# A change to a kernel

A Trainium2 kernel in Tile for eight cores. Each change is traced through the code before it is run; then its result is given, and at the end why.

## The inputs

From the reference program:

~~~python
D_MODEL = 2048
BATCH = 1
SEQ = 256
DEPTH = 1
HEAD_DIM = 64
Q_BLOCK = 128
A_GROUPS = ((128, 1), (512, 4), (2048, 16))
A_HEADS_PER_GROUP = 4
A_HEADS = A_HEADS_PER_GROUP * len(A_GROUPS)
B_HEADS = 8
B_KV_HEADS = 2
B_WINDOW = 128
C_HEADS = 12
C_KV_HEADS = 2
CMP_BLOCK = 32
CMP_STRIDE = 16
CMP_HIDDEN = 256
SLC_BLOCK = 64
SLC_TOPK = 16
C_WINDOW = 512
N_BRANCHES = 3
D_FF = 5632
RMS_EPS = 1e-6
NEG_INF = -1e30
A_OUT = A_HEADS_PER_GROUP * HEAD_DIM
B_OUT = B_HEADS * HEAD_DIM
C_OUT = C_HEADS * HEAD_DIM
A_QKV_COLS = 3 * A_HEADS * HEAD_DIM
B_Q_COLS = B_HEADS * HEAD_DIM
B_KV_COLS = 2 * B_KV_HEADS * HEAD_DIM
C_Q_COLS = C_HEADS * HEAD_DIM
C_KV_COLS = 6 * C_KV_HEADS * HEAD_DIM
C_GATE_COLS = 3 * C_HEADS
GATE_COLS = N_BRANCHES * D_MODEL
IN_COLS = A_QKV_COLS + B_Q_COLS + B_KV_COLS + C_Q_COLS + C_KV_COLS + C_GATE_COLS + GATE_COLS
kernel_name = 'hybrid_dilated_sink_nsa_macaron'
_drawn_inputs = setup_float32
def setup_float32(seed: int = 0) -> dict:
    key = jax.random.key(0)
    ks = jax.random.split(key, 18)
    f32 = jnp.float32
    def dense(k, shape, fan_in):
        return jax.random.normal(k, shape, f32) * (fan_in ** -0.5)
    def gain(k, shape):
        return 1.0 + 0.05 * jax.random.normal(k, shape, f32)
    return {
        'x': jax.random.normal(ks[0], (BATCH, SEQ, D_MODEL), f32),
        'ffn1_norm': gain(ks[1], (DEPTH, D_MODEL)),
        'ffn1_w_gu': dense(ks[2], (DEPTH, D_MODEL, 2 * D_FF), D_MODEL),
        'ffn1_w_down': dense(ks[3], (DEPTH, D_FF, D_MODEL), D_FF),
        'mix_norm': gain(ks[4], (DEPTH, D_MODEL)),
        'w_in': dense(ks[5], (DEPTH, D_MODEL, IN_COLS), D_MODEL),
        'qk_gain': gain(ks[6], (DEPTH, 3, 2, HEAD_DIM)),
        'sinks': 0.5 * jax.random.normal(ks[7], (DEPTH, B_HEADS), f32),
        'cmp_pos': 0.02 * jax.random.normal(ks[8], (DEPTH, 2, CMP_BLOCK, HEAD_DIM), f32),
        'cmp_w1': dense(ks[9], (DEPTH, 2, CMP_BLOCK * HEAD_DIM, CMP_HIDDEN), CMP_BLOCK * HEAD_DIM),
        'cmp_w2': dense(ks[10], (DEPTH, 2, CMP_HIDDEN, HEAD_DIM), CMP_HIDDEN),
        'w_branch_a': dense(ks[11], (DEPTH, A_OUT, D_MODEL), A_OUT),
        'w_branch_b': dense(ks[12], (DEPTH, B_OUT, D_MODEL), B_OUT),
        'w_branch_c': dense(ks[13], (DEPTH, C_OUT, D_MODEL), C_OUT),
        'w_out': dense(ks[14], (DEPTH, D_MODEL, D_MODEL), D_MODEL),
        'ffn2_norm': gain(ks[15], (DEPTH, D_MODEL)),
        'ffn2_w_gu': dense(ks[16], (DEPTH, D_MODEL, 2 * D_FF), D_MODEL),
        'ffn2_w_down': dense(ks[17], (DEPTH, D_FF, D_MODEL), D_FF),
    }
def setup_float32(seed=0):
    import zlib
    import numpy as np
    out = dict(_drawn_inputs(seed))
    spreads = {}
    factors = {'qk_gain': 3.224, 'sinks': 33.146, 'cmp_pos': 8.0, 'ffn2_norm': 2.906}
    for name, (base, spread) in spreads.items():
        noise = np.random.default_rng([zlib.crc32(name.encode()), seed]).standard_normal(out[name].shape)
        drawn = base * np.exp(spread * noise) if base else spread * noise
        out[name] = __import__('jax').numpy.asarray(drawn.astype(out[name].dtype))
    for name, factor in factors.items():
        out[name] = (out[name] * factor).astype(out[name].dtype)
    return out
def setup_inputs():
    return {k: jnp.asarray(v).astype(jnp.bfloat16) for k, v in setup_float32(0).items()}
~~~

## The kernel

This version passes the check below. Parts that the changes do not touch are left out, as marked.

~~~python
import numpy as np
from concourse import bass, mybir
BF = mybir.dt.bfloat16
F32 = mybir.dt.float32
AF = mybir.ActivationFunctionType
OP = mybir.AluOpType
AX = mybir.AxisListType
RG = [list(range(8))]
ALL = ("core_a", "core_b", "hbm")
EPS = 1e-6
NEG = -1e30
def input_shard_spec():
# ... lines 13 to 21 left out
def _tables():
# ... lines 23 to 33 left out
    mask = np.stack([np.where(m, 0.0, NEG) for m in kinds], 1).astype(np.float32)
    mask = mask.reshape(2, 128, 5 * 256)
    cend = 16 * np.arange(15) + 31
    d = t[:, None] - cend[None, :]
    relc = np.where(d >= 0, -d, NEG).astype(np.float32)
# ... lines 39 to 46 left out
    scale = np.ones(72, np.float32)
# ... lines 48 to 58 left out
    for u in range(72):
        if u < 12:
            kind[u], scale[u], flag[u] = 0, 0.125, 1
# ... lines 62 to 67 left out
        elif u < 44:
            kind[u], scale[u], flag[u] = 2, 0.125, 1
# ... lines 70 to 75 left out
        elif u < 60:
            kind[u], scale[u], flag[u] = 4, 0.125, 1
# ... lines 78 to 86 left out
    for r in range(8):
        for i in range(9):
            u, b, h = 9 * r + i, i // 2, i % 2
            oneh[r, 7 * h + kind[u], b] = scale[u]
            fl[r, 64 * h : 64 * h + 64, b] = flag[u] / 64.0
            fv[r, 64 * h : 64 * h + 64, b] = flag[u] * EPS + (1 - flag[u])
    fl[:, :, 5:11] = fv * EPS
    fl[:, 2:4, 11] = 1.0
    hi, lo = hilo(fv.transpose(0, 2, 1) / 2048.0)
    fb = np.stack([-hi, -lo, hi, lo], 1)
    fb = np.tile(fb, (1, 8, 1, 1)).reshape(8, 32, 768)
    gbase = np.zeros((14, 128), np.float32)
    gbase[6, :64] = 1
    gbase[13, 64:] = 1
    ident = np.eye(128, dtype=np.float32)
    blk = np.zeros((128, 128), np.float32)
# ... lines 103 to 112 stand in the diff
            kids[d].append(o)
    rank = {}
    def height(o):
        if o["name"] not in rank:
            rank[o["name"]] = o["dur"] + max([HOP + height(k) for k in kids[o["name"]]], default=0.0)
# ... lines 118 to 155 stand in the diff
    b16 = ml_dtypes.bfloat16
    maskn, tokt, slt, oneh, flt, fbn, gbase, identn, blkn, augn = _tables()
    d_mask = nc.inline_tensor(maskn.astype(b16), name="t_mask")
    d_tok = nc.inline_tensor(tokt, name="t_tok")
    d_sl = nc.inline_tensor(slt, name="t_sl")
    d_oneh = nc.inline_tensor(oneh.astype(b16), name="t_oneh")
    d_fl = nc.inline_tensor(flt, name="t_fl")
    d_fb = nc.inline_tensor(fbn.astype(b16), name="t_fb")
    d_gb = nc.inline_tensor(gbase.astype(b16), name="t_gb")
    d_id = nc.inline_tensor(np.concatenate([identn, blkn], 1).astype(b16), name="t_id")
# ... lines 166 to 168 left out
    pair = pid // 2
# ... lines 170 to 172 left out
    V, S, T, G, Y = nc.vector, nc.scalar, nc.tensor, nc.gpsimd, nc.sync
    ds = bass.ds
    E = mybir.EngineType
    def after(dma, ins_):
        tc.add_manual_dep(
            dma.ins,
            ins_.ins.name,
            mybir.DependencyInfo(mybir.DependencyClass.Sync, mybir.DependencyReason.DATA),
            reason="pace of the loads",
        )
    with (
# ... lines 184 to 186 left out
        tc.psum_pool(name="acc", bufs=6) as accp,
        tc.psum_pool(name="aux", bufs=2) as auxp,
        tc.manual_schedule(engines={E.PE, E.Activation, E.SP, E.DVE}),
    ):
        def acc():
            return accp.tile([128, 2, 256], F32, name="acc", tag="acc")
        def aux(shape=(128, 512), dt=F32):
            return auxp.tile(list(shape), dt, name="aux", tag="aux")
# ... lines 195 to 200 left out
        S.dma_start(out=idb[:], in_=d_id[:, :])
        S.dma_start(out=gall[:], in_=ins["ffn1_norm"][0].rearrange("(k p) -> k p", p=128))
        for q in range(4):
            Y.dma_start(out=x_sb[:, :, q * 512 : (q + 1) * 512], in_=x_d[:, :, q * 512 : (q + 1) * 512])
        S.preload_act_table_set("silu_and_others")
        ident, blk = idb[:, 0:128], idb[:, 128:256]
        def load_gu(name, wgu):
            w = ins[name][0].rearrange("(k p) n -> p k n", p=128)
            for kc in range(8):
                ks = slice(2 * kc, 2 * kc + 2)
                if kc % 4 == 0:
                    k8 = slice(2 * kc, 2 * kc + 8)
                    Y.dma_start(out=wgu[:, k8, 704:768], in_=w[:, k8, ds(pid * 704 + (5632 + 640), 64)])
                Y.dma_start(out=wgu[:, ks, 0:704], in_=w[:, ks, ds(pid * 704, 704)])
                Y.dma_start(out=wgu[:, ks, 768:1408], in_=w[:, ks, ds(pid * 704 + 5632, 640)])
# ... lines 216 to 225 left out
        list(load_down("ffn1_w_down", wd1))
# ... lines 227 to 230 left out
        def load_wq(s, j):
            ks = slice(2 * j, 2 * j + 2)
            return Y.dma_start(out=wq[s][:, ks, 0:576], in_=win[s][:, ks, ds(pid * 576, 576)])
        def load_wcg(s):
            return Y.dma_start(out=wq[s][:, :, 576:612], in_=win[s][:, :, 4608:4644])
        def load_wg(s, b):
            return Y.dma_start(out=wg[s][:, :, b, :], in_=win[s][:, :, ds(pid * 256 + (4644 + 2048 * b), 256)])
# ... lines 238 to 240 left out
        load_wg(0, 0)
        identf = sb.tile([128, 128], F32, name="identf")
        G.dma_start(out=identf[:], in_=d_idf[:, :])
        xs_sb = sb.tile([128, 2, 256], BF, name="xs_sb")
        for s in range(2):
            G.dma_start(out=xs_sb[:, :, s * 128 : (s + 1) * 128], in_=x_d[:, :, ds(pid * 128 + 1024 * s, 128)])
        gmix = sb.tile([128, 2, 2], BF, name="gmix")
        for i, n in enumerate(("mix_norm", "ffn2_norm")):
            for s in range(2):
                G.dma_start(out=gmix[:, i, s : s + 1], in_=ins[n][0:1, ds(pid * 128 + 1024 * s, 128)].rearrange("a p -> p a"))
        qkg = ins["qk_gain"][0].rearrange("a b d -> (a b) d")
        rows = sb.tile([1, 72], BF, name="rows")
        G.dma_start(out=rows[0:1, 0:64], in_=qkg[5:6, :])
        G.dma_start(out=rows[0:1, 64:72], in_=ins["sinks"][:, :])
        posr = sb.tile([32, 128], BF, name="posr")
        G.dma_start(out=posr[:], in_=ins["cmp_pos"][0].rearrange("v (j t) d -> (v j) (t d)", t=2))
        fl = sb.tile([128, 12], F32, name="fl")
        G.dma_start(out=fl[:], in_=d_fl[ds(pid, 1), :, :].rearrange("a p f -> (a p) f"))
        fbt = sb.tile([32, 768], BF, name="fbt", tag="PT1")
        G.dma_start(out=fbt[:], in_=d_fb[ds(pid, 1), :, :].rearrange("a p f -> (a p) f"))
        oh = sb.tile([14, 5], BF, name="oh")
        G.dma_start(out=oh[:], in_=d_oneh[ds(pid, 1), :, :].rearrange("a p f -> (a p) f"))
        gb = sb.tile([14, 128], BF, name="gb")
        G.dma_start(out=gb[:], in_=d_gb[:, :])
        G.dma_start(out=gb[0:6, 0:64], in_=qkg)
        G.dma_start(out=gb[7:13, 64:128], in_=qkg)
        tok = sb.tile([128, 17], F32, name="tok")
        G.dma_start(out=tok[:], in_=d_tok[ds(hq, 1), :, :].rearrange("a p f -> (a p) f"))
        sl = sb.tile([128, 3], F32, name="sl")
        G.dma_start(out=sl[:], in_=d_sl[ds(pair, 1), :, :].rearrange("a p f -> (a p) f"))
        maskt = sb.tile([128, 5, 256], BF, name="maskt")
        G.dma_start(out=maskt[:], in_=d_mask[ds(hq, 1), :, :].rearrange("a p f -> (a p) f"))
        cw2 = sb.tile([128, 2, 2, 64], BF, name="cw2")
        G.dma_start(out=cw2[:], in_=ins["cmp_w2"][0].rearrange("v (h p) d -> p v h d", p=128))
# ... lines 275 to 283 left out
        V.tensor_scalar(hident[:], ident, 0.5, None, op0=OP.mult)
# ... lines 285 to 290 left out
        for q in range(4):
            pt = accp.tile([128, 4, 256], BF, name="pt", tag="acc")
# ... lines 293 to 296 left out
            for kk in range(4):
                k = 4 * q + kk
                if kk % 2 == 0:
                    V.tensor_scalar(xg[:, k, :], pt[:, kk, :], g1[:, k : k + 1], None, op0=OP.mult)
                else:
                    S.activation(xg[:, k, :], pt[:, kk, :], AF.Copy, scale=g1[:, k : k + 1])
        ss1 = sb.tile([128, 2], F32, name="ss1")
        junk = sb.tile([128, 2048], BF, name="junk", tag="z0")
        for h in range(2):
            S.activation(junk[:], x_sb[:, h, :], AF.Square, accum_out=ss1[:, h : h + 1])
        def rstd_parts(ss, name):
            ms = sb.tile([128, 2], F32, name=name + "_ms")
            G.tensor_scalar(ms[:], ss, 1.0 / 2048, EPS, op0=OP.mult, op1=OP.add)
            rs = sb.tile([128, 2], F32, name=name + "_rs")
            G.tensor_tensor(rs[:], ms[:], mhalf[:, 0:2], op=OP.pow)
# ... lines 312 to 321 left out
        def gate_up(rhs, ss, rname, wk_, name, ksplit, mid=None):
# ... lines 323 to 338 left out
            for i in (5, 0, 1, 2, 3, 4):
# ... lines 340 to 342 left out
                P = 128 if i < 5 else 64
                gs = wk.tile([128, 256], F32, name="gs", tag="gs")
# ... lines 345 to 355 left out
        def evac(dst, src, i):
            if i % 2 == 0:
                return V.tensor_copy(dst, src)
            return S.activation(dst, src, AF.Copy)
        kgb = sb.tile([128, 72], F32, name="kgb")
# ... lines 361 to 394 left out
        V.tensor_scalar(hg[:], g2[:, 1, :], 0.5, None, op0=OP.mult)
        for s in range(2):
            V.tensor_scalar(xrg[:, s, :], xres[:, s, :], g2[:, 0, s : s + 1], None, op0=OP.mult)
        ys = [sb.tile([128, 8, 256], BF, name=f"f1_y{s}", tag=f"y{s}") for s in range(2)]
        def dn(a, q, m, kbs, first, last):
            for j, kb in enumerate(kbs):
                n = kn(kb)
                T.matmul(a[:, q, :], lhsT=wd1[0:n, kb, m * 128 : (m + 1) * 128], rhs=hid[0:n, kb, :], start=(first and j == 0), stop=(last and j == len(kbs) - 1))
        def dn_pair(s, r):
            a = acc()
            for q in range(2):
                dn(a, q, 8 * s + r + q, KB, q == 0, q == 1)
            return evac(ys[s][:, r : r + 2, :], a[:], r // 2)
        a4 = [acc() for _ in range(4)]
        for j, kb in enumerate(KB):
            for k, a in enumerate(a4):
                for q in range(2):
                    dn(a, q, 2 * k + q, (kb,), j == 0 and q == 0, j == 5 and q == 1)
        for k, a in enumerate(a4):
            yev = evac(ys[0][:, 2 * k : 2 * k + 2, :], a[:], k)
        def keep_warm(n):
            w = aux()
            for _ in range(n):
# ... lines 418 to 423 left out
        def send_x(a, gcol, residg, resid, xdst, c, s, nm):
            snd = sb.tile([128, 256], BF, name=f"{nm}_s{s}", tag=f"s{s}")
            V.scalar_tensor_tensor(snd[:], a, gcol, residg[:, s, :], op0=OP.mult, op1=OP.add)
            V.scalar_tensor_tensor(xdst[:, s, :], a, c, resid[:, s, :], op0=OP.mult, op1=OP.add)
            sq = wk.tile([128, 256], BF, name="sq", tag="sq")
            i = V.tensor_tensor(sq[:], xdst[:, s, :], xdst[:, s, :], op=OP.mult)
# ... lines 430 to 438 left out
        def send_stat_rows(sqs):
# ... lines 440 to 445 left out
            i = V.scalar_tensor_tensor(sst[:], ps[:], fl[0:4, 11:12], hi[:], op0=OP.mult, op1=OP.subtract)
# ... lines 447 to 451 left out
        def stats_of(es, nm):
            ss = sb.tile([128, 2], F32, name=nm + "_ss")
            i = V.tensor_reduce(ss[:], es[2][:].rearrange("p r h -> p h r"), axis=AX.X, op=OP.add)
# ... lines 455 to 463 left out
        A2A = "R p S f -> S p R f"
        AG = "R p f -> S p R f"
        def qblk(b):
            return acq[b][:, 0, :]
        def qmm(b, n):
            M = 128 if b < 4 else 100
            T.matmul(qblk(b)[0:M], lhsT=wq[n // 8][:, n % 8, b * 128 : b * 128 + M], rhs=rhs(n), start=(n == 0), stop=(n == 15))
        with tc.collective(replica_groups=RG, shared_outs=[zs[0][:], zs[1][:], es[0][:], es[1][:], str_[:]], sems=5) as cc:
# ... lines 472 to 474 left out
            for j in range(4):
                d = load_wq(1, j)
                if j == 0:
                    after(d, yev)
# ... lines 479 to 483 left out
            after(load_cw1(0, 1), sqi)
# ... lines 485 to 488 left out
            after(load_cw1(1, 0), ev)
# ... lines 490 to 492 left out
            acq += [acc() for _ in range(5)]
# ... lines 494 to 504 left out
            n_ = cc.remote_dma_broadcast_einops(str_[:], sst[:], remote_sem=cc.sems[4], repeat="R p f -> S (R p) f")
            cc.wait_inc(cc.sems[4], n_, acquire=[str_[:]])
            after(load_wg(1, 0), ssti)
            load_wg(0, 1)
# ... lines 509 to 511 left out
        S.preload_act_table_set("natural_log_exp_and_others")
# ... lines 513 to 523 left out
        ag = [acc()]
        def gmm(b, d, n):
            T.matmul(ag[b][:, d, :], lhsT=wg[n // 8][:, n % 8, b, d * 128 : (d + 1) * 128], rhs=rhs(n), start=(n == 0 and d == 0), stop=(n == 15 and d == 1))
        def gpair(k, ns):
            if k == len(ag):
                ag.append(acc())
            for n in ns:
                gmm(k, 0, n)
                gmm(k, 1, n)
        with tc.collective(replica_groups=RG, shared_outs=[E2[0:64]], sems=1) as cc:
            def qb_(b, ns):
                for n in ns:
                    qmm(b, n)
            def rows_of(b):
                return 128 if b != 4 else 100
            def norm_a(b):
                M = rows_of(b)
                sq = wk.tile([128, 256], BF, name="sqq", tag="sq")
                S.activation(sq[0:M], qblk(b)[0:M], AF.Square)
                return sq
            def norm_b(b, sq):
                M = rows_of(b)
                pss = aux((128, 256))
                if sq is not None:
# ... lines 548 to 553 stand in the diff
                return V.scalar_tensor_tensor(qs[0:M, b, :], qblk(b)[0:M], gn[0:M, b : b + 1], mcs[b][0:M], op0=OP.mult, op1=OP.mult)
            incs = []
# ... lines 556 to 596 stand in the diff
        V.tensor_copy(cgl[64:100], cgt[64:100, ds(hq * 128, 128)])
        th = sb.tile([128, 6, 256], BF, name="th")
        def gates_out(k):
            for d in range(2):
                gs = wk.tile([128, 256], F32, name="gs", tag="gs")
                V.tensor_tensor(gs[:], ag[k][:, d, :], rb2[:], op=OP.mult)
                S.activation(th[:, 3 * d + k, :], gs[:], AF.Tanh, scale=0.5)
        wmix = sb.tile([128, 7168], BF, name="wmix", tag="wd")
        wB = wmix[:, 0:1024].rearrange("p (a n) -> p a n", a=4)
        wC = wmix[:, 1024:2048].rearrange("p (a n) -> p a n", a=4)
# ... lines 607 to 614 left out
        for s in range(2):
            Y.dma_start(out=wo[:, :, s * 128 : (s + 1) * 128], in_=wo_d[:, :, ds(pid * 128 + 1024 * s, 128)])
        w2_d = ins["ffn2_w_gu"][0].rearrange("(s r p) n -> s p r n", s=2, p=128)
        wgu2 = [sb.tile([128, 8, 1408], BF, name=f"wgu2{s}", tag=f"R2{s}") for s in range(2)]
        def load_gu2_strip(s):
            return Y.dma_start(out=wgu2[s][:, :, 704:768], in_=w2_d[s][:, :, ds(pid * 704 + (5632 + 640), 64)])
        def load_gu2(s, j):
            ks = slice(2 * j, 2 * j + 2)
            d = Y.dma_start(out=wgu2[s][:, ks, 0:704], in_=w2_d[s][:, ks, ds(pid * 704, 704)])
            Y.dma_start(out=wgu2[s][:, ks, 768:1408], in_=w2_d[s][:, ks, ds(pid * 704 + 5632, 640)])
# ... lines 625 to 627 left out
        def qap(u, k=68):
            return E2[0:k, ds(u, 1), ds(hq * 128, 128)].rearrange("p a f -> p (a f)")
        def kap(u):
            return E2[0:68, ds(u, 1), :].rearrange("p a f -> p (a f)")
        SL = [(pair + 4 * g, pair + (12 + 4 * g)) for g in range(3)]
        SL += [(pair * 2 + (36 + j), 44 + grp) for j in range(2)]
        SL += [(pair * 3 + (48 + j), grp + (64 + 4 * i)) for j in range(3) for i in range(2)]
# ... lines 635 to 638 left out
        sps = {}
        gps = {}
        def mask_mm(slots, mk):
            a = acc()
            gps[slots[0]] = a
            T.matmul(a[:, 0 : len(slots), :], lhsT=ident, rhs=mk, start=True, stop=False)
        def score_mm(slots):
            a = gps[slots[0]]
            for k, i in enumerate(slots):
                T.matmul(a[:, k, :], lhsT=qap(SL[i][0]), rhs=kap(SL[i][1]), start=False, stop=(k == len(slots) - 1))
                sps[i] = a[:, k, :]
        nmx = sb.tile([128, 10], F32, name="nmx")
        den = sb.tile([128, 10], F32, name="den")
# ... lines 652 to 658 left out
        vt = sb.tile([128, 2, 6, 64], BF, name="vt")
        osb = sb.tile([128, 3, 128], BF, name="osb")
        VU = [24 + pair, 28 + pair, 32 + pair, 46 + grp, 66 + grp, 70 + grp]
        cg3 = cg[:].rearrange("p (j b) -> p j b", b=3)
        def Ps(i, n=1):
            t_, k_ = (P0, i) if i < 5 else (P1, i - 5)
            return t_[:, k_, :] if n == 1 else t_[:, k_ : k_ + n, :]
        def PTs(i, n):
            t_, k_ = (PT0, i) if i < 5 else (PT1, i - 5)
            return t_[:, k_ : k_ + n]
        def v_transposes(h):
            pv = aux((128, 6, 64), BF)
            for i, u in enumerate(VU):
                T.transpose(pv[:, i, :], E2[0:64, ds(u, 1), h * 128 : (h + 1) * 128].rearrange("p a f -> p (a f)"), ident[0:64, 0:64])
            S.activation(vt[:, h], pv[:], AF.Copy)
        def t3_copies(v):
            for par in range(2):
                srcv = E2[0:64, ds(grp + (60 + 2 * v), 1), :].rearrange("p a (n j t) -> p (a t) j n", j=8, t=2)
                S.activation(T3[64 * par : 64 * par + 64, v, 0:8, 0:15], srcv[:, par, :, 0:15], AF.Copy)
                G.tensor_copy(T3[64 * par : 64 * par + 64, v, 8:16, 0:15], srcv[:, par, :, 1:16])
        def diag(k, c):
            if k < 3:
                V.tensor_scalar(dgs[:, k, :], ident, cf[:, c : c + 1], None, op0=OP.mult)
            else:
                g = cg3[:, (k - 3) // 2, 1 + (k - 3) % 2 : 2 + (k - 3) % 2]
                V.tensor_scalar(dgs[:, k, :], ident, cf[:, c : c + 1], g, op0=OP.mult, op1=OP.mult)
        def transposed(i0, n, dk, e):
            tp = aux((128, n, 2, 128))
            for i in range(n):
                for h in range(2):
                    T.matmul(tp[:, i, h, :], lhsT=Ps(i0 + i)[:, h * 128 : (h + 1) * 128], rhs=dgs[:, dk[i], :], start=True, stop=True)
            evac(PTs(i0, n), tp[:], e)
        def pv_mm(o, i, vi, first, last):
            for h in range(2):
                T.matmul(o, lhsT=vt[:, h, vi, :], rhs=PTs(i, 1)[:, 0, h, :], start=(first and h == 0), stop=(last and h == 1))
        def exp_c(j):
            for i in (2 * j, 2 * j + 1):
                S.activation(Ps(5 + i), sps[5 + i], AF.Exp, bias=nmx[:, 4 + i : 5 + i], accum_out=den[:, 4 + i : 5 + i])
        def max_c(j):
            V.tensor_reduce(nmx[:, 4 + 2 * j : 6 + 2 * j], gps[5 + 2 * j][:], axis=AX.X, op=OP.max, negate=True)
        def coef_c(j):
            c2 = slice(4 + 2 * j, 6 + 2 * j)
            V.reciprocal(cf[:, c2], den[:, c2])
# ... lines 702 to 777 stand in the diff
        chb = sb.tile([128, 4, 15], BF, name="chb")
        ckv = sb.tile([16, 64], F32, name="ckv")
        csq = sb.tile([16, 64], F32, name="csq")
        cst = sb.tile([16, 2], F32, name="cst")
        crs = sb.tile([16, 1], F32, name="crs")
        vc = sb.tile([16, 64], BF, name="vc")
        kc = sb.tile([16, 64], BF, name="kc")
        kct = sb.tile([64, 16], BF, name="kct")
        sc = sb.tile([128, 3, 15], F32, name="sc")
        mc3 = sb.tile([128, 3], F32, name="mc3")
        dc3 = sb.tile([128, 3], F32, name="dc3")
        pcb = sb.tile([128, 3, 16], BF, name="pcb")
        pct = sb.tile([16, 3, 128], BF, name="pct")
        cth = sb.tile([128, 36], F32, name="cth")
# ... lines 792 to 899 stand in the diff
        EO = ov.tile([128, 3, 8, 128], BF, name="EO", offset=36864)
        MG = [sb.tile([128, 8, 256], BF, name=f"MG{d}", tag=f"y{d}") for d in range(2)]
        fs = es_pair("n", "z") + [sb.tile([128, 8, 2], F32, name="n_st")]
        rhs2 = rhs_of(fs)
        x2 = sb.tile([128, 2, 256], F32, name="x2")
        mg = sb.tile([128, 2, 256], BF, name="mg")
        with tc.collective(replica_groups=RG, shared_outs=[EO[:], MG[0][:], MG[1][:], fs[0][:], fs[1][:], fs[2][:]], sems=6) as cc:
            n_ = cc.remote_dma_broadcast_einops(EO[:], osb[:], remote_sem=cc.sems[0], repeat="R p b f -> S p b R f")
            cc.wait_inc(cc.sems[0], n_, acquire=[EO[:]])
            def eo(b, p, lo=0, hi=128):
                return EO[lo:hi, b, 2 * p : 2 * p + 2, :].rearrange("p r f -> p (r f)")
            for dblk in range(2):
                dsl = slice(dblk * 128, (dblk + 1) * 128)
                ab, ac, aa = acc(), acc(), acc()
# ... lines 914 to 922 left out
                V.scalar_tensor_tensor(tb[:, 0, :], th[:, 3 * dblk + 1, :], 1.0, ab[:, 0, :], op0=OP.add, op1=OP.mult)
                V.scalar_tensor_tensor(tb[:, 2, :], th[:, 3 * dblk, :], 1.0, aa[:, 0, :], op0=OP.add, op1=OP.mult)
                V.tensor_tensor(tb[:, 0, :], tb[:, 0, :], tb[:, 2, :], op=OP.add)
                V.scalar_tensor_tensor(tb[:, 1, :], th[:, 3 * dblk + 2, :], 1.0, ac[:, 0, :], op0=OP.add, op1=OP.mult)
                mgi = V.tensor_tensor(mg[:, dblk, :], tb[:, 0, :], tb[:, 1, :], op=OP.add)
                after(load_gu2(0, 2 + dblk), mgi)
                n_ = cc.remote_dma_broadcast_einops(MG[dblk][:], mg[:, dblk, :], remote_sem=cc.sems[1 + dblk], repeat=AG)
                cc.wait_inc(cc.sems[1 + dblk], n_, acquire=[MG[dblk][:]])
            ao = [acc(), acc()]
# ... lines 932 to 937 left out
            for s in range(2):
                omm(s, 1)
                snd, sq, _ = send_x(ao[s][:, 0, :], hg[:, s : s + 1], x1g, x1, x2, 0.5, s, "n")
                sqs.append(sq)
# ... lines 942 to 948 left out
        after(load_gu2_strip(1), ssi)
# ... lines 950 to 952 left out
        list(load_down("ffn2_w_down", wd2))
# ... lines 954 to 964 left out
        def d2(a, q, m, kbs, first, last):
            for j, kb in enumerate(kbs):
                n = kn(kb)
                T.matmul(a[:, q, :], lhsT=wd2[0:n, kb, m * 128 : (m + 1) * 128], rhs=hid[0:n, kb, :], start=(first and j == 0), stop=(last and j == len(kbs) - 1))
        def d2_pair(s, r):
            a = acc()
            for q in range(2):
                d2(a, q, 8 * s + r + q, KB, q == 0, q == 1)
            if s == 1 and r == 6:
                V.tensor_copy(yp[s][:, r, :], a[:, 0, :])
                S.activation(yp[s][:, r + 1, :], a[:, 1, :], AF.Copy)
            else:
                evac(yp[s][:, r : r + 2, :], a[:], r // 2)
        with tc.collective(replica_groups=RG, shared_outs=[t_[:] for t_ in zp + fp], sems=6) as cc:
# ... lines 979 to 981 left out
            def finish(s):
                for h in range(2):
# ... lines 984 to 987 left out
                    V.tensor_tensor(fo[:], a[:], x2t[:, h, s, :], op=OP.add)
                    n_ = cc.remote_dma_broadcast_einops(fp[s][:, h], fo[:], remote_sem=cc.sems[2 + 2 * s + h], repeat=AG)
                    cc.wait_inc(cc.sems[2 + 2 * s + h], n_, acquire=[fp[s][:, h]])
            a4 = [acc() for _ in range(4)]
            for j, kb in enumerate(KB):
                for k, a in enumerate(a4):
                    for q in range(2):
                        d2(a, q, 2 * k + q, (kb,), j == 0 and q == 0, j == 5 and q == 1)
            for k, a in enumerate(a4):
                evac(yp[0][:, 2 * k : 2 * k + 2, :], a[:], k)
# ... lines 998 to 1006 left out
        for s in range(2):
            for h in range(2):
                o_d = out[0, h * 128 : (h + 1) * 128, s * 1024 : (s + 1) * 1024]
                (Y if h == 0 else S).dma_start(out=o_d, in_=fp[s][:, h].rearrange("p r f -> p (r f)"))
~~~

## The check

Each version is built for the chip and then run in the instruction-level simulator with its race detector on. The run must end, and the outputs must be finite and agree with the reference within bounds. A version can fail by a data race, a semaphore race, a deadlock, NaN or inf, wrong values, a read of memory that it has not written, or a refusal by the build. The simulator fills memory that was never written with NaN and refuses most reads of bytes that still belong to an earlier tile. Tile gives a tile its slot at its first write; tiles of one tag take their slots in the order in which the code first writes them, while other ready work may be reordered; a deadlock over slots is found when the kernel is built.

## Change 1, to the kernel above

~~~diff
--- before.py
+++ after.py
@@ -103,10 +103,10 @@
     blk[:64, :64] = 1
     blk[64:, 64:] = 1
     return mask, tok, sl, oneh, fl, fb, gbase, ident, blk, aug
-E2T = 4.6
+E2T = 3.6
+GT = ((-9.0, -9.0, 2.2), (-9.0, 3.8, 5.4))
 HOP = 0.22
-def run_plan(ops, slots):
-    by = {o["name"]: o for o in ops}
+def run_plan(ops, slots, free_at, pool):
     kids = {o["name"]: [] for o in ops}
     for o in ops:
         for d in o["deps"]:
@@ -118,38 +118,39 @@
         return rank[o["name"]]
     for o in ops:
         height(o)
-    free_at = {"P": 0.0, "A": 0.0, "V": 0.0, "G": 0.0}
-    slots = {k: [0.0] * n for k, n in slots.items()}
+    free_at, slots = dict(free_at), {k: list(v) for k, v in slots.items()}
     done, where, left, order = {}, {}, list(ops), []
     while left:
         best = None
         for o in left:
             if any(d not in done for d in o["deps"]):
                 continue
-            if o["alloc"] and not slots[o["alloc"]]:
+            pools = [p for p in o["alloc"] if slots[p]]
+            if o["alloc"] and not pools:
                 continue
             for e in o["eng"]:
                 t = max(free_at[e], o["at"])
                 for d in o["deps"]:
                     t = max(t, done[d] + (HOP if where[d] != e else 0.0))
-                if o["alloc"]:
-                    t = max(t, min(slots[o["alloc"]]) + HOP)
-                key = (round(t + 0.15 * o["low"], 2) if o["low"] else t, o["low"], -rank[o["name"]])
+                p = min(pools, key=lambda q: min(slots[q])) if pools else None
+                if p:
+                    t = max(t, min(slots[p]) + HOP)
+                key = (round(t + (0.05 + 0.1 * o["low"] if o["low"] else 0.0), 2), o["low"], -rank[o["name"]])
                 if best is None or key < best[0]:
-                    best = (key, o, e, t)
+                    best = (key, o, e, t, p)
         assert best is not None
-        _, o, e, t = best
+        _, o, e, t, p = best
         left.remove(o)
-        if o["alloc"]:
-            slots[o["alloc"]].remove(min(slots[o["alloc"]]))
+        if p:
+            slots[p].remove(min(slots[p]))
+            pool[o["name"]] = p
         done[o["name"]] = free_at[e] = t + o["dur"]
         where[o["name"]] = e
         for f in o["free"]:
-            slots[f].append(t + o["dur"])
-        order.append((t, len(order), o, e))
-    for _, _, o, e in sorted(order, key=lambda v: v[:2]):
-        o["fn"](e)
-    return order
+            slots[pool[f]].append(t + o["dur"])
+        order.append((t, len(order), o, e, p))
+    for _, _, o, e, p in sorted(order, key=lambda v: v[:2]):
+        o["fn"](e, p)
 def kernel(tc, ins, outs):
     nc = tc.nc
     import ml_dtypes
@@ -548,6 +549,8 @@
                     T.matmul(pss[0:M], lhsT=bls[0:M, b, 0:M], rhs=sq[0:M], start=True, stop=False)
                 T.matmul(pss[0:M], lhsT=fbt[:, b * 128 : b * 128 + M], rhs=str_[:], start=sq is None, stop=True)
                 S.activation(mcs[b][0:M], pss[0:M], AF.Ln, bias=fl[0:M, 5 + b : 6 + b])
+            def norm_c(b):
+                M = rows_of(b)
                 S.activation(mcs[b][0:M], mcs[b][0:M], AF.Exp, scale=-0.5)
             def norm_d(b):
                 M = 128 if b < 4 else 64
@@ -556,41 +559,44 @@
             def send_units(b):
                 for h in range(2 if b < 4 else 1):
                     incs.append(cc.remote_dma_broadcast_einops(E2v[:, :, 2 * b + h], qs[64 * h : 64 * h + 64, b], remote_sem=cc.sems[0], repeat=AG))
+            def finish_block(b):
+                norm_c(b)
+                norm_d(b)
+                send_units(b)
             qb_(0, range(8, 16))
             sq0 = norm_a(0)
             qb_(1, range(8, 12))
             norm_b(0, sq0)
+            finish_block(0)
             qb_(1, range(12, 16))
             sq1 = norm_a(1)
-            norm_d(0)
-            send_units(0)
-            qb_(2, range(8, 16))
+            qb_(2, range(8, 13))
+            norm_b(1, sq1)
+            qb_(2, range(13, 16))
             sq2 = norm_a(2)
-            norm_b(1, sq1)
-            norm_d(1)
-            send_units(1)
+            finish_block(1)
+            qb_(3, range(8, 14))
+            norm_b(2, sq2)
+            qb_(3, range(14, 16))
+            sq3 = norm_a(3)
+            finish_block(2)
+            qb_(4, range(8, 14))
+            norm_b(3, sq3)
+            qb_(4, range(14, 16))
+            sq4 = norm_a(4)
+            finish_block(3)
+            gpair(0, range(0, 2))
+            norm_b(4, sq4)
+            finish_block(4)
             norm_b(5, None)
-            qb_(3, range(8, 16))
-            sq3 = norm_a(3)
-            norm_b(2, sq2)
-            norm_d(2)
-            send_units(2)
-            qb_(4, range(8, 16))
-            norm_b(3, sq3)
-            sq4 = norm_a(4)
-            norm_d(3)
-            send_units(3)
-            gpair(0, range(0, 3))
-            norm_b(4, sq4)
-            norm_d(4)
-            send_units(4)
+            norm_c(5)
             cc.wait_inc(cc.sems[0], sum(incs), acquire=[E2[0:64]])
             for s in range(2):
                 G.tensor_scalar(x1g[:, s, :], x1[:, s, :], g2[:, 1, s : s + 1], None, op0=OP.mult)
             qend = V.tensor_tensor(cgt[64:100], qblk(4)[64:100], mc1[64:100], op=OP.mult)
-        after(load_wg(1, 1), qend)
-        for s in range(2):
-            load_wg(s, 2)
+        after(load_wg(0, 2), qend)
+        load_wg(1, 1)
+        load_wg(1, 2)
         S.preload_act_table_set("exp_and_others")
         cg = sb.tile([128, 9], F32, name="cg")
         cgl = sb.tile([128, 128], F32, name="cgl")
@@ -702,76 +708,78 @@
             for i in range(2):
                 diag(3 + 2 * j + i, 4 + 2 * j + i)
         ops = []
-        def op(name, eng, dur, deps, fn, alloc=None, free=(), low=0, at=0.0):
+        def bank(p, shape=(128, 512), dt=F32):
+            return (accp if p == "acc" else auxp).tile(list(shape), dt, name=p, tag=p)
+        def op(name, eng, dur, deps, fn, alloc=(), free=(), low=0, at=0.0):
             ops.append(dict(name=name, eng=eng, dur=dur, deps=deps.split(), fn=fn, alloc=alloc, free=free, low=low, at=at))
         R_ = {}
         BIG = (0, 2, 3, 5, 7, 9)
         gnum = {g: groups[i] for i, g in enumerate(BIG)}
         for g in BIG:
             n = len(gnum[g][0])
-            op(f"mask{g}", "P", 0.13 * n, "", lambda e, g=g: mask_mm(*gnum[g]), alloc="acc")
-            op(f"score{g}", "P", 0.13 * n, f"mask{g}", lambda e, g=g: score_mm(gnum[g][0]), at=E2T)
-        op("mx0", "V", 0.6, "score0", lambda e: V.tensor_reduce(nmx[:, 0:1], gps[0][:], axis=AX.XY, op=OP.max, negate=True))
-        op("mx2", "V", 0.33, "score2", lambda e: V.tensor_reduce(nmx[:, 1:2], sps[2], axis=AX.X, op=OP.max, negate=True))
-        op("mxA", "V", 0.07, "mx0 mx2", lambda e: V.tensor_tensor(nmx[:, 0:1], nmx[:, 0:1], nmx[:, 1:2], op=OP.min))
-        op("exA0", "A", 0.66, "mxA", lambda e: S.activation(Ps(0, 2), gps[0][:], AF.Exp, bias=nmx[:, 0:1], accum_out=den[:, 0:1]), free=("acc",))
-        op("exA2", "A", 0.45, "mxA", lambda e: S.activation(Ps(2), sps[2], AF.Exp, bias=nmx[:, 0:1], accum_out=den[:, 1:2]), free=("acc",))
-        def den_a(e):
+            op(f"mask{g}", "P", 0.13 * n, "", lambda e, p, g=g: mask_mm(*gnum[g]), alloc=("acc",))
+            op(f"score{g}", "P", 0.13 * n, f"mask{g}", lambda e, p, g=g: score_mm(gnum[g][0]), at=E2T)
+        op("mx0", "V", 0.6, "score0", lambda e, p: V.tensor_reduce(nmx[:, 0:1], gps[0][:], axis=AX.XY, op=OP.max, negate=True))
+        op("mx2", "V", 0.33, "score2", lambda e, p: V.tensor_reduce(nmx[:, 1:2], sps[2], axis=AX.X, op=OP.max, negate=True))
+        op("mxA", "V", 0.07, "mx0 mx2", lambda e, p: V.tensor_tensor(nmx[:, 0:1], nmx[:, 0:1], nmx[:, 1:2], op=OP.min))
+        op("exA0", "A", 0.66, "mxA", lambda e, p: S.activation(Ps(0, 2), gps[0][:], AF.Exp, bias=nmx[:, 0:1], accum_out=den[:, 0:1]), free=("mask0",))
+        op("exA2", "A", 0.45, "mxA", lambda e, p: S.activation(Ps(2), sps[2], AF.Exp, bias=nmx[:, 0:1], accum_out=den[:, 1:2]), free=("mask2",))
+        def den_a(e, p):
             V.tensor_tensor(den[:, 0:1], den[:, 0:1], den[:, 1:2], op=OP.add)
             V.reciprocal(cf[:, 0:1], den[:, 0:1])
             diag(0, 0)
         op("cfA", "V", 0.45, "exA0 exA2", den_a)
-        def mx_b(e):
+        def mx_b(e, p):
             V.tensor_reduce(nmx[:, 2:4], gps[3][:], axis=AX.X, op=OP.max, negate=True)
             V.tensor_tensor(nmx[:, 2:4], nmx[:, 2:4], nsink[:], op=OP.min)
             V.tensor_tensor(es2[:], nmx[:, 2:4], sink[:], op=OP.add)
-        def ex_b(e):
+        def ex_b(e, p):
             for j in range(2):
                 S.activation(Ps(3 + j), sps[3 + j], AF.Exp, bias=nmx[:, 2 + j : 3 + j], accum_out=den[:, 2 + j : 3 + j])
             S.activation(es2[:], es2[:], AF.Exp)
-        def den_b(e):
+        def den_b(e, p):
             V.tensor_tensor(den[:, 2:4], den[:, 2:4], es2[:], op=OP.add)
             V.reciprocal(cf[:, 2:4], den[:, 2:4])
             diag(1, 2)
             diag(2, 3)
         op("mxB", "V", 0.8, "score3", mx_b)
-        op("exB", "A", 1.0, "mxB", ex_b, free=("acc",))
+        op("exB", "A", 1.0, "mxB", ex_b, free=("mask3",))
         op("cfB", "V", 0.6, "exB", den_b)
         for j in range(3):
-            op(f"mxC{j}", "V", 0.6, f"score{5 + 2 * j}", lambda e, j=j: max_c(j))
-            op(f"exC{j}", "A", 0.9, f"mxC{j}", lambda e, j=j: exp_c(j), free=("acc",))
-            op(f"cfC{j}", "V", 0.55, f"exC{j} cg", lambda e, j=j: coef_c(j))
+            op(f"mxC{j}", "V", 0.6, f"score{5 + 2 * j}", lambda e, p, j=j: max_c(j))
+            op(f"exC{j}", "A", 0.9, f"mxC{j}", lambda e, p, j=j: exp_c(j), free=(f"mask{5 + 2 * j}",))
+            op(f"cfC{j}", "V", 0.55, f"exC{j} cg", lambda e, p, j=j: coef_c(j))
         def tmm(key, i0, n, dk):
-            def f(e):
-                tp = aux((128, n, 2, 128))
+            def f(e, p):
+                tp = bank(p, (128, n, 2, 128))
                 for i in range(n):
                     for h in range(2):
                         T.matmul(tp[:, i, h, :], lhsT=Ps(i0 + i)[:, h * 128 : (h + 1) * 128], rhs=dgs[:, dk[i], :], start=True, stop=True)
                 R_[key] = tp
             return f
         def tev(key, i0, n):
-            return lambda e: evac(PTs(i0, n), R_[key][:], 0 if e == "V" else 1)
+            return lambda e, p: evac(PTs(i0, n), R_[key][:], 0 if e == "V" else 1)
         TG = {"A0": (0, 2, (0, 0), "exA0 cfA"), "A2": (2, 1, (0,), "exA2 cfA"), "B": (3, 2, (1, 2), "cfB")}
         TG.update({f"C{j}": (5 + 2 * j, 2, (3 + 2 * j, 4 + 2 * j), f"cfC{j}") for j in range(3)})
         for key, (i0, n, dk, dep) in TG.items():
-            op("t" + key, "P", 0.15 * n, dep, tmm(key, i0, n, dk), alloc="aux")
-            op("e" + key, "VA", 0.28 * n, "t" + key, tev(key, i0, n), free=("aux",))
+            op("t" + key, "P", 0.15 * n, dep, tmm(key, i0, n, dk), alloc=("aux", "acc"))
+            op("e" + key, "VA", 0.28 * n, "t" + key, tev(key, i0, n), free=("t" + key,))
         def vtr(h):
-            def f(e):
-                pv = aux((128, 6, 64), BF)
+            def f(e, p):
+                pv = bank(p, (128, 6, 64), BF)
                 for i, u in enumerate(VU):
                     T.transpose(pv[:, i, :], E2[0:64, ds(u, 1), h * 128 : (h + 1) * 128].rearrange("p a f -> p (a f)"), ident[0:64, 0:64])
                 R_["v", h] = pv
             return f
         for h in range(2):
-            op(f"vt{h}", "P", 0.33, "", vtr(h), alloc="aux", at=E2T)
-            op(f"ve{h}", "VA", 0.38, f"vt{h}", lambda e, h=h: evac(vt[:, h], R_["v", h][:], 0 if e == "V" else 1), free=("aux",))
+            op(f"vt{h}", "P", 0.33, "", vtr(h), alloc=("aux", "acc"), at=E2T)
+            op(f"ve{h}", "VA", 0.38, f"vt{h}", lambda e, p, h=h: evac(vt[:, h], R_["v", h][:], 0 if e == "V" else 1), free=(f"vt{h}",))
         for v in range(2):
             for par in range(2):
                 srcv = E2[0:64, ds(grp + (60 + 2 * v), 1), :].rearrange("p a (n j t) -> p (a t) j n", j=8, t=2)
                 dst = T3[64 * par : 64 * par + 64, v]
-                op(f"t3a{v}{par}", "VA", 0.2, "", lambda e, d=dst, q=srcv, p=par: evac(d[:, 0:8, 0:15], q[:, p, :, 0:15], 0 if e == "V" else 1), at=E2T)
-                op(f"t3b{v}{par}", "G", 0.35, "", lambda e, d=dst, q=srcv, p=par: G.tensor_copy(d[:, 8:16, 0:15], q[:, p, :, 1:16]), at=E2T)
+                op(f"t3a{v}{par}", "VA", 0.2, "", lambda e, p, d=dst, q=srcv, z=par: evac(d[:, 0:8, 0:15], q[:, z, :, 0:15], 0 if e == "V" else 1), at=E2T)
+                op(f"t3b{v}{par}", "G", 0.35, "", lambda e, p, d=dst, q=srcv, z=par: G.tensor_copy(d[:, 8:16, 0:15], q[:, z, :, 1:16]), at=E2T)
         pcs = sb.tile([128, 4], F32, name="pcs")
         ch = sb.tile([128, 4, 15], F32, name="ch")
         cth2 = sb.tile([128, 4, 15], F32, name="cth2")
@@ -792,108 +800,107 @@
         def bc3(t, n):
             return t.rearrange("p (a o) -> p a o", o=1).to_broadcast([128, n, 15])
         def mlp(v):
-            def f(e):
+            def f(e, p):
                 if v == 0:
-                    R_["pc"] = aux((128, 4, 16))
+                    R_["pc"] = bank(p, (128, 4, 16))
                 for hh in range(2):
                     for j in range(16):
                         T.matmul(R_["pc"][:, 2 * v + hh, :], lhsT=cw1[:, v, j, hh * 128 : (hh + 1) * 128], rhs=T3[:, v, j, :], start=(j == 0), stop=(j == 15))
             return f
-        def hidden(e):
+        def hidden(e, p):
             V.tensor_copy(pcs[:], R_["pc"][:, :, 15])
             V.tensor_tensor(ch[:], R_["pc"][:, :, 0:15], bc3(pcs[:], 4), op=OP.add)
-        def mlp2(e):
-            pkv = R_["pkv"] = aux((16, 2, 64))
+        def mlp2(e, p):
+            pkv = R_["pkv"] = bank(p, (16, 2, 64))
             for v in range(2):
                 for hh in range(2):
                     T.matmul(pkv[0:15, v, :], lhsT=chb[:, 2 * v + hh, :], rhs=cw2[:, v, hh, :], start=(hh == 0), stop=(hh == 1))
-        def rms_c(e):
+        def rms_c(e, p):
             G.tensor_scalar(cst[0:15, 1:2], cst[0:15, 0:1], 1.0 / 64, EPS, op0=OP.mult, op1=OP.add)
             G.tensor_tensor(crs[0:15], cst[0:15, 1:2], mhalf[0:15, 0:1], op=OP.pow)
-        def ktr(e):
-            R_["pkt"] = aux((64, 16), BF)
+        def ktr(e, p):
+            R_["pkt"] = bank(p, (64, 16), BF)
             T.transpose(R_["pkt"][:, 0:15], kc[0:15], ident[0:15, 0:15])
-        def cscore(e):
-            pcc = R_["pcc"] = aux((128, 3, 16))
+        def cscore(e, p):
+            pcc = R_["pcc"] = bank(p, (128, 3, 16))
             for j in range(3):
                 T.matmul(pcc[:, j, 0:15], lhsT=qap(pair * 3 + (48 + j), 64), rhs=kct[:, 0:15], start=True, stop=True)
-        def cmax(e):
+        def cmax(e, p):
             V.tensor_tensor(sc[:], R_["pcc"][:, :, 0:15], bcmp[:], op=OP.add)
             V.tensor_reduce(mc3[:], sc[:], axis=AX.X, op=OP.max)
             V.tensor_tensor(sc[:], sc[:], bc3(mc3[:], 3), op=OP.subtract)
-        def cnorm(e):
+        def cnorm(e, p):
             V.tensor_reduce(dc3[:], sc[:], axis=AX.X, op=OP.add)
             V.reciprocal(dc3[:], dc3[:])
             V.scalar_tensor_tensor(dc3[:], dc3[:], tok[:, 16:17], cg3[:, :, 0], op0=OP.mult, op1=OP.mult)
             V.tensor_tensor(pcb[:, :, 0:15], sc[:], bc3(dc3[:], 3), op=OP.mult)
-        def ctr(e):
-            tpc = R_["tpc"] = aux((16, 3, 128), BF)
+        def ctr(e, p):
+            tpc = R_["tpc"] = bank(p, (16, 3, 128), BF)
             for j in range(3):
                 T.transpose(tpc[0:15, j, :], pcb[:, j, 0:15], ident)
-        op("mlp0", "P", 0.8, "t3a00 t3a01 t3b00 t3b01", mlp(0), alloc="aux")
+        op("mlp0", "P", 0.8, "t3a00 t3a01 t3b00 t3b01", mlp(0), alloc=("aux", "acc"))
         op("mlp1", "P", 0.8, "mlp0 t3a10 t3a11 t3b10 t3b11", mlp(1))
-        op("hidden", "V", 0.35, "mlp1", hidden, free=("aux",))
-        op("htanh", "A", 0.14, "hidden", lambda e: S.activation(cth2[:], ch[:], AF.Tanh, scale=0.5))
-        op("hmul", "V", 0.13, "htanh", lambda e: V.scalar_tensor_tensor(chb[:], cth2[:], 1.0, ch[:], op0=OP.add, op1=OP.mult))
-        op("mlp2", "P", 0.14, "hmul", mlp2, alloc="aux")
-        op("ckv", "V", 0.13, "mlp2", lambda e: V.tensor_scalar(ckv[0:15], R_["pkv"][0:15, 0, :], 0.5, None, op0=OP.mult))
-        op("csq", "A", 0.24, "ckv", lambda e: S.activation(csq[0:15], ckv[0:15], AF.Square, accum_out=cst[0:15, 0:1]))
-        op("vc", "V", 0.13, "mlp2", lambda e: V.tensor_scalar(vc[0:15], R_["pkv"][0:15, 1, :], 0.5, None, op0=OP.mult), free=("aux",))
+        op("hidden", "V", 0.35, "mlp1", hidden, free=("mlp0",))
+        op("htanh", "A", 0.14, "hidden", lambda e, p: S.activation(cth2[:], ch[:], AF.Tanh, scale=0.5))
+        op("hmul", "V", 0.13, "htanh", lambda e, p: V.scalar_tensor_tensor(chb[:], cth2[:], 1.0, ch[:], op0=OP.add, op1=OP.mult))
+        op("mlp2", "P", 0.14, "hmul", mlp2, alloc=("aux", "acc"))
+        op("ckv", "V", 0.13, "mlp2", lambda e, p: V.tensor_scalar(ckv[0:15], R_["pkv"][0:15, 0, :], 0.5, None, op0=OP.mult))
+        op("csq", "A", 0.24, "ckv", lambda e, p: S.activation(csq[0:15], ckv[0:15], AF.Square, accum_out=cst[0:15, 0:1]))
+        op("vc", "V", 0.13, "ckv", lambda e, p: V.tensor_scalar(vc[0:15], R_["pkv"][0:15, 1, :], 0.5, None, op0=OP.mult), free=("mlp2",))
         op("rms", "G", 0.95, "csq", rms_c)
-        op("kc", "V", 0.2, "rms", lambda e: V.scalar_tensor_tensor(kc[0:15], ckv[0:15], crs[0:15], kgb[0:15, 0:64], op0=OP.mult, op1=OP.mult))
-        op("ktr", "P", 0.07, "kc", ktr, alloc="aux")
-        op("kct", "V", 0.07, "ktr", lambda e: V.tensor_copy(kct[:, 0:15], R_["pkt"][:, 0:15]), free=("aux",))
-        op("csc", "P", 0.1, "kct", cscore, alloc="aux")
-        op("cmax", "V", 0.5, "csc", cmax, free=("aux",))
-        op("cexp", "A", 0.13, "cmax", lambda e: S.activation(sc[:], sc[:], AF.Exp))
+        op("kc", "V", 0.2, "rms", lambda e, p: V.scalar_tensor_tensor(kc[0:15], ckv[0:15], crs[0:15], kgb[0:15, 0:64], op0=OP.mult, op1=OP.mult))
+        op("ktr", "P", 0.07, "kc", ktr, alloc=("aux", "acc"))
+        op("kct", "V", 0.07, "ktr", lambda e, p: V.tensor_copy(kct[:, 0:15], R_["pkt"][:, 0:15]), free=("ktr",))
+        op("csc", "P", 0.1, "kct", cscore, alloc=("aux", "acc"))
+        op("cmax", "V", 0.5, "csc", cmax, free=("csc",))
+        op("cexp", "A", 0.13, "cmax", lambda e, p: S.activation(sc[:], sc[:], AF.Exp))
         op("cnorm", "V", 0.7, "cexp cg", cnorm)
-        op("ctr", "P", 0.18, "cnorm", ctr, alloc="aux")
-        op("pct", "VA", 0.38, "ctr", lambda e: evac(pct[0:15], R_["tpc"][0:15], 0 if e == "V" else 1), free=("aux",))
-        def cgt_(e):
-            R_["pgt"] = aux((128, 36))
+        op("ctr", "P", 0.18, "cnorm", ctr, alloc=("aux", "acc"))
+        op("pct", "VA", 0.38, "ctr", lambda e, p: evac(pct[0:15], R_["tpc"][0:15], 0 if e == "V" else 1), free=("ctr",))
+        def cgt_(e, p):
+            R_["pgt"] = bank(p, (128, 36))
             T.transpose(R_["pgt"][:], cgl[64:100, :], identf[64:100, 64:100])
-        op("cgT", "P", 0.2, "", cgt_, alloc="aux", at=E2T - 0.5)
-        op("cgh", "A", 0.1, "cgT", lambda e: S.activation(cth[:], R_["pgt"][:], AF.Tanh, scale=0.5), free=("aux",))
-        op("cg", "V", 0.07, "cgh", lambda e: V.tensor_scalar(cg[:], cth[:, ds(pair * 9, 9)], 0.5, 0.5, op0=OP.mult, op1=OP.add))
-        def out_bank(e):
+        op("cgT", "P", 0.2, "", cgt_, alloc=("aux", "acc"), at=E2T - 0.5)
+        op("cgh", "A", 0.1, "cgT", lambda e, p: S.activation(cth[:], R_["pgt"][:], AF.Tanh, scale=0.5), free=("cgT",))
+        op("cg", "V", 0.07, "cgh", lambda e, p: V.tensor_scalar(cg[:], cth[:, ds(pair * 9, 9)], 0.5, 0.5, op0=OP.mult, op1=OP.add))
+        def out_bank(e, p):
             if "op" not in R_:
                 R_["op"] = acc()[:].rearrange("p a f -> p (a f)")[:, 0:384].rearrange("p (b f) -> p b f", b=3)
             return R_["op"]
-        def pv_b(e):
-            o = out_bank(e)
+        def pv_b(e, p):
+            o = out_bank(e, p)
             for j in range(2):
                 pv_mm(o[64 * j : 64 * j + 64, 0, :], 3 + j, 3, True, True)
-        def pv_a(e):
-            o = out_bank(e)
+        def pv_a(e, p):
+            o = out_bank(e, p)
             for g in range(3):
                 pv_mm(o[0:64, 2, :], g, g, g == 0, g == 2)
         def pv_c(j):
-            def f(e):
+            def f(e, p):
                 o = R_["op"][0:64, 1, :] if j == 0 else R_["op"][64:128, j, :]
                 for i in range(2):
                     pv_mm(o, 5 + 2 * j + i, 4 + i, i == 0, False)
                 T.matmul(o, lhsT=vc[0:15, :], rhs=pct[0:15, j, :], start=False, stop=True)
             return f
-        op("pvA", "P", 0.45, "eA0 eA2 ve0 ve1", pv_a, alloc="acc")
+        op("pvA", "P", 0.45, "eA0 eA2 ve0 ve1", pv_a, alloc=("acc",))
         op("pvB", "P", 0.3, "pvA eB", pv_b)
         for j in range(3):
             op(f"pvC{j}", "P", 0.35, f"pvB eC{j} vc pct", pv_c(j))
-        op("ob", "VA", 0.16, "pvB", lambda e: evac(osb[:, 0, :], R_["op"][:, 0, :], 0 if e == "V" else 1))
-        op("oc", "V", 0.33, "pvC0 pvC1 pvC2", lambda e: R_.__setitem__("oend", V.tensor_copy(osb[:, 1:3, :], R_["op"][:, 1:3, :])), free=("acc",))
+        op("ob", "VA", 0.16, "pvB", lambda e, p: evac(osb[:, 0, :], R_["op"][:, 0, :], 0 if e == "V" else 1))
+        op("oc", "V", 0.33, "pvC0 pvC1 pvC2", lambda e, p: R_.__setitem__("oend", V.tensor_copy(osb[:, 1:3, :], R_["op"][:, 1:3, :])), free=("pvA",))
+        chain = [(0, n) for n in range(2, 16)] + [(k, n) for k in (1, 2) for n in range(8)] + [(k, n) for k in (1, 2) for n in range(8, 16)]
+        prev = ""
+        for i, (k, n) in enumerate(chain):
+            op(f"g{k}_{n}", "P", 0.27, prev, lambda e, p, k=k, n=n: gpair(k, (n,)), alloc=("acc",) if k and n == 0 else (), low=1 + (i >= 14), at=E2T + GT[n // 8][k])
+            prev = f"g{k}_{n}"
         for k in range(3):
-            for n in range(3 if k == 0 else 0, 16):
-                dep = "" if n == (3 if k == 0 else 0) else f"g{k}_{n - 1}"
-                if k and n == 0:
-                    dep = f"g{k - 1}_15"
-                first = k and n == 0
-                op(f"g{k}_{n}", "P", 0.27, dep, lambda e, k=k, n=n: gpair(k, (n,)), alloc="acc" if first else None, low=1 + k, at=E2T + (-9, 2.2, 5.4)[k])
             for d in range(2):
-                def g_v(e, k=k, d=d):
+                def g_v(e, p, k=k, d=d):
                     gs = R_["gs", k, d] = wk.tile([128, 256], F32, name="gs", tag="gs")
                     V.tensor_tensor(gs[:], ag[k][:, d, :], rb2[:], op=OP.mult)
-                op(f"gv{k}{d}", "V", 0.36, f"g{k}_15" + (f" gv{k}0" if d else ""), g_v, free=("acc",) if d else (), low=4)
-                op(f"ga{k}{d}", "A", 0.33, f"gv{k}{d}", lambda e, k=k, d=d: S.activation(th[:, 3 * d + k, :], R_["gs", k, d][:], AF.Tanh, scale=0.5), low=4)
-        run_plan(ops, {"acc": 5, "aux": 2})
+                op(f"gv{k}{d}", "V", 0.36, f"g{k}_15" + (f" gv{k}0" if d else ""), g_v, free=(f"g{k}_0",) if d else (), low=3)
+                op(f"ga{k}{d}", "A", 0.33, f"gv{k}{d}", lambda e, p, k=k, d=d: S.activation(th[:, 3 * d + k, :], R_["gs", k, d][:], AF.Tanh, scale=0.5), low=3)
+        run_plan(ops, {"acc": [0.0, 0.0, 0.0, 1.4, 2.8], "aux": [0.5, 0.5]}, {"P": 0.0, "A": 3.2, "V": 2.8, "G": 2.0}, {"g0_0": "acc"})
         oend = R_["oend"]
         after(load_gu2(0, 1), oend)
         S.preload_act_table_set("silu_and_others")
~~~

### Trace

1. The hunks, in order.
 - `E2T` 4.6→3.6, and a new table `GT`: planner times only.
 - `run_plan`: new arguments `free_at`, `pool`; an op may name several PSUM pools; frees name the allocating op; callbacks take `(e, p)`; the key is rounded.
 - `norm_b` loses the Exp on `mcs[b]`, which becomes `norm_c`.
 - The block sequence is reordered with `finish_block` (tags `sq`, `aux`, nine sends on `cc.sems[0]`), and `gpair(0, range(0, 2))` replaces three trips.
 - The `load_wg` order changes.
 - The plan's ops get `bank(p, ...)` on tags `acc`/`aux`; `vc` depends on `ckv`; the gate chain is interleaved.
 - `run_plan` starts with five acc slots and two aux slots.

2. Norm split: does every `mcs[b]` still get Ln then Exp before use? `norm_b` ends with Ln into `mcs[b][0:M]`. `norm_c` runs Exp in place on the same engine with the same `rows_of(b)`. `finish_block(b)` is called for b = 0,1,2,3,4, each after its `norm_b`; b = 5 gets `norm_b(5, None)` then `norm_c(5)`. `norm_d(b)` follows `norm_c(b)` inside `finish_block`. Row counts agree: 128, and 100 for b = 4, whose `norm_d` uses 64. `qend` reads `mc1`, whose definition is left out, as is that of `rb2`; all six Exp results are issued before both. No unwritten read appears.

3. Are all matmul trips still issued? Block 0 takes 8–15. Block 1 takes 8–11 and 12–15. Block 2 takes 8–12 and 13–15. Blocks 3 and 4 take 8–13 and 14–15. Each `norm_a(b)` comes after that block's last trip. The `norm_b` matmuls in between go to an aux bank, so a `start=True` there clears `has_written` bits in its own bank only; the Trainium skill's PSUM page limits the clearing to one 2 KiB bank and the quadrants written. Block 2's partial sum survives.

4. Can the new order cycle between PE and ACT? PE at `norm_b(1)` waits for `sq1` on ACT. ACT reaches `norm_a(1)` after Ln and Exp of block 0, which wait on `pss` of block 0, earlier on PE. At block 4, `norm_b(4)` on PE follows two gate trips; ACT's `norm_a(4)` precedes `finish_block(3)`, whose DVE reads need Exp 3 only. Every wait points backwards in issue order. At most one `sq` tile is pending and the two aux slots rotate with the Ln reads. No cycle.

5. Sends: b = 0..3 give two each and b = 4 one, so nine increments enter `incs`, all appended before `sum(incs)`. The source `qs[64*h..., b]` is written by `norm_d(b)` first. Semaphore and target count are unchanged.

6. Loads: previously (1,1), (0,2), (1,2) after `qend`; now (0,2), (1,1), (1,2). The same three slices of `wg` are written once each, and no load is lost. The chain reads `wg[0]` b=1, then `wg[0]` b=2, then `wg[1]` b=1, b=2; all are issued on SP without needing a chain result. The `after` edge rests on `qend`, which is on DVE before the plan.

7. Gate chain trips: 14 with k = 0, n = 2..15; with n = 0,1 issued earlier the sum is complete. Then k=1 n 0–7, k=2 n 0–7, k=1 n 8–15, k=2 n 8–15, linked by `prev`. `gpair` appends when `k == len(ag)`: at k=1 the length is 1, at k=2 it is 2, so the append happens at the ops carrying `alloc=("acc",)`. Could interleaving two open groups break accumulation? They are two tiles in two banks. Within one bank, only `gmm(k,0,0)` has start; `gmm(k,1,0)` finds its bits cleared and overwrites. `GT[n // 8][k]` indexes 0..1 and 0..2. Fine.

8. Free names: does every `pool[f]` exist? `mask0/2/3/5/7/9`, `tA0…tC2`, `vt0/1`, `mlp0`, `mlp2`, `ktr`, `csc`, `ctr`, `cgT`, `pvA`, `g1_0`, `g2_0` all carry an alloc, and `g0_0` is seeded as `"acc"`. Each freeing op depends, directly or through a chain, on its allocator. Callbacks, including `g_v(e, p, k=k, d=d)` and the lambdas with `z=par`, accept two positional arguments.

9. Does the freeing op come after the last access? exA0, exA2, exB and exC read after the max ops. `hidden` is the only reader of `pc`. `mlp2` has two readers, `ckv` and `vc`; `vc` now depends on `ckv`, so its free is last. For the output bank, `ob` reads it and `oc` frees it, with no dependency between them. `ob` could be planned after `oc`, making the plan's slot free slightly early. But `oc` needs pvC0–2, which need `pct` and every `eC`; the only allocators that could follow it are g1_0 and g2_0, and `ob` needs only `pvB` and would itself be a plain read, not waiting on those. No cycle comes of it.

10. Slot counts: acc has six bufs. `ag[0]` holds one, and the five `acq` tiles have their last readers (`norm_d`, `qend`) issued before the plan, so five is right. Aux has two, with the `pss` readers all issued. By hand: `g0_2` at t=0 (key 0.15 against a mask's 0.22). Three masks take the zero-time slots, the fourth waits until 1.62, the fifth until 3.02. The sixth mask finds `pools` empty and is skipped until an ex op returns a slot. Then g1_0, g2_0, the sixth mask, pvA and the t-ops share five.

11. Could the planner hit `assert best is not None`? g1 holds a bank while g1_8 waits on g2_7, which needs a second acc slot. The worst holders together are g1 (1), g2 (1) and pvA (1), under five. Masks free themselves through score, max and exp without another allocation. Transposes free through their own evacuation, and the aux pair always returns. Progress exists.

12. Is emission order safe? An op's `t` is at least each dependency's end, and durations are positive; an allocator's `t` is at least the freeing end plus `HOP`. After sorting by `t`, every reader of the old tile precedes the new tile's first write. All these PSUM tiles are first written on PE, in that order. This is acyclic whatever real times are.

13. Bank legality: the largest `bank` shape is `(128, 2, 2, 128)` fp32, 2048 bytes, one bank, same as an acc tile. Bf16 transposes in an acc bank keep their type, as `pt` already does; the next tenant opens with `start=True`. GpSimd ops in the plan touch `T3`, `cst`, `crs`, which are SBUF.

14. `gs` in `wk`: the plan models no slots for it, and its bufs are left out. gv00 and gv01 precede ga00 and ga01, and g1_15 is held until at least 7.4 plus its trips, so the earlier tanh ops have room on ACT. A cycle would need ACT ops ahead of ga00 that depend on DVE ops after gv10; nothing printed shows one.

15. Weighing: no printed line gives a fault. The riskiest access is a transpose or score bank borrowed from `acc` while g1 and g2 both hold one; `t = max(t, min(slots[p]) + HOP)` with `slots[pool[f]].append(t + o["dur"])` closes it. The residual risk is the unmodelled `gs` tag. The forecast is a pass.

Verdict before the run: it passes the check (chance of passing: 86 in 100).

### Result

The version passed the check.

## Why change 1 passed

A near version deadlocked:

~~~text
concourse.bass_interp.DeadlockException: Deadlock detected!
Tile acc_953 (needed by I-954, InstMatmult from kernel.py::650) is waiting for a slot of tag 'acc' (without tag= or offset=, a tile's tag is its name) of pool 'acc' (bufs=6); all of that tag's slots are held by acc_777, acc_929, acc_931, acc_933, acc_935, acc_943.
Tile wgu20_896 (needed by I-898, InstDMACopy from kernel.py::626) is waiting for a slot of tag 'R20' of pool 'sb' (bufs=1); all of that tag's slots are held by wqg0_154.
If the tiles on a line above must be live at the same time, raise bufs= for their tag or give some of them another tag.
[cut]
~~~

From that version to this one:

~~~diff
--- before.py
+++ after.py
@@ -107,5 +107,5 @@
 GT = ((-9.0, -9.0, 2.2), (-9.0, 3.8, 5.4))
 HOP = 0.22
-def run_plan(ops, slots, free_at):
+def run_plan(ops, slots, free_at, pool):
     kids = {o["name"]: [] for o in ops}
     for o in ops:
@@ -120,5 +120,5 @@
         height(o)
     free_at, slots = dict(free_at), {k: list(v) for k, v in slots.items()}
-    done, where, pool, left, order = {}, {}, {}, list(ops), []
+    done, where, left, order = {}, {}, list(ops), []
     while left:
         best = None
@@ -901,6 +901,5 @@
                 op(f"gv{k}{d}", "V", 0.36, f"g{k}_15" + (f" gv{k}0" if d else ""), g_v, free=(f"g{k}_0",) if d else (), low=3)
                 op(f"ga{k}{d}", "A", 0.33, f"gv{k}{d}", lambda e, p, k=k, d=d: S.activation(th[:, 3 * d + k, :], R_["gs", k, d][:], AF.Tanh, scale=0.5), low=3)
-        pool_of_g0 = dict(name="g0_0", eng="P", dur=0.0, deps=[], fn=lambda e, p: None, alloc=("acc",), free=(), low=0, at=0.0)
-        run_plan([pool_of_g0] + ops, {"acc": [-9.0, 0.0, 0.0, 0.0, 1.4, 2.8], "aux": [0.5, 0.5]}, {"P": 0.0, "A": 3.2, "V": 2.8, "G": 2.0})
+        run_plan(ops, {"acc": [0.0, 0.0, 0.0, 1.4, 2.8], "aux": [0.5, 0.5]}, {"P": 0.0, "A": 3.2, "V": 2.8, "G": 2.0}, {"g0_0": "acc"})
         oend = R_["oend"]
         after(load_gu2(0, 1), oend)
~~~

The place most exposed is the count of free `acc` slots. The pool has `bufs=6`, and when the plan starts `ag[0]`, opened by `gpair(0, range(0, 2))`, already holds one. `run_plan(ops, {"acc": [0.0, 0.0, 0.0, 1.4, 2.8], ...}, ..., {"g0_0": "acc"})` gives the planner five and records the pool that gv01 will refund.

The near version listed six and expected a dummy op, `pool_of_g0`, to claim the slot marked -9.0. Nothing depends on "g0_0", since the chain starts with `prev = ""` and g0_2, so its rank is 0. At equal time and `low` the key prefers higher rank, and any mask outranks it. The masks therefore took -9.0 and the other entries, and all six were emitted with `ag[0]` still open.

The message fits: six `acc` tiles held (likely acc_777 as `ag[0]`, the rest five mask banks) and a sixth mask's matmul needing acc_953. By the plan's times that mask is queued on PE before any score (`at=E2T`, 3.6) and before the gate chain ends, so neither an Exp nor gv01 can release a bank. The `R20` line is likely a follow-on.

The deciding rule, from the code and the message, is that the planner must not be given more slots than are really free. In the passing version five masks plus `ag[0]` make six.

The trace in hindsight. The forecast was right. Step 10 decided it: six bufs less the one of `ag[0]` gives five, and "The sixth mask finds `pools` empty" is exactly what the near version lost. Step 8 added the seeded `g0_0`, step 11 the planner's progress, step 12 the emission order. One sentence of step 11 is false: masks do not all free themselves "without another allocation", since `exA0` waits for `mxA`, which needs `mx2` and so the bank of `mask2`. It does no harm, because `mask0` and `mask2` rank among the first three masks planned. Step 10's "share five" is a lower count: gv01 later returns the bank of `ag[0]`, which makes six. Recounted: 0.15 against 0.22, 14 trips, nine sends and 7.4 hold. The times 1.62 and 3.02 are the earliest that the slots allow; a gate trip is then on PE, so the plan starts those masks at 1.73 and 3.07. Step 14 rested on the left-out bufs of `wk`; the pass settles that doubt for the build and the simulator, and likewise step 9's doubt over ob and oc. The chip was not run.

To carry over. When a build-time planner orders instructions over pool slots, subtract every tile still open at its start from `bufs` before planning. A zero-length dummy op with no dependents does not reserve a slot if ties go to higher rank.
